# A change to a kernel

A Trainium2 kernel in raw Bass. Each change is traced through the code before it is run; then its result is given, and at the end why.

## The inputs

From the reference program:

~~~python
D_MODEL = 2048
BATCH = 1
SEQ = 512
DEPTH = 2
N_MIXERS = 2
ROPE_THETA = 500000.0
NORM_EPS = 1e-6
BLOCK = 128
POS_OFFSET_MAX = 1024
NEG_INF = -1e30
MLA_HEADS = 16
MLA_Q_RANK = 512
MLA_KV_RANK = 512
MLA_NOPE = 128
MLA_ROPE = 64
MLA_V = 128
MLA_WIDTH = MLA_HEADS * MLA_V
MLA_IN = MLA_Q_RANK + MLA_KV_RANK + MLA_ROPE + MLA_WIDTH
SWA_Q_HEADS = 32
SWA_KV_HEADS = 4
SWA_GROUP = SWA_Q_HEADS // SWA_KV_HEADS
SWA_HEAD_DIM = 64
SWA_WINDOW = 128
SWA_ROPE_DIM = SWA_HEAD_DIM // 4
SWA_WIDTH = SWA_Q_HEADS * SWA_HEAD_DIM
SWA_KV_WIDTH = SWA_KV_HEADS * SWA_HEAD_DIM
SWA_IN = SWA_WIDTH + 2 * SWA_KV_WIDTH + SWA_WIDTH
N_MLA = (DEPTH + 1) // 2
N_SWA = DEPTH // 2
DEPTH_2 = 1
CHUNK = 64
D_MIX = D_MODEL
SB_WIDTH = D_MIX // 2
LRU_WIDTH = D_MIX - SB_WIDTH
SB_HEAD_DIM = 128
SB_HEADS = SB_WIDTH // SB_HEAD_DIM
LRU_BLOCKS = 8
LRU_BLOCK_DIM = LRU_WIDTH // LRU_BLOCKS
CONV_WIDTH = 4
LRU_C = 8.0
Q_BLOCK = 128
EPS = 1e-6
D_IN = 4 * SB_WIDTH + 2 * LRU_WIDTH
def setup_inputs(seed=0):
    out = dict(first_inputs(seed))
    for name, value in second_inputs(seed + 1).items():
        if name != "x":
            out[name + "_2"] = value
    return out
def setup_inputs(seed=0):
    import zlib
    import numpy as np
    out = dict(_drawn_inputs(seed))
    spreads = {}
    factors = {'layer_norm': 3.785,
     'mla_q_norm': 8.0,
     'mla_kv_norm': 7.579,
     'swa_sinks': 6.419,
     'norm_gain_2': 5.326,
     'q_norm_gain_2': 8.0,
     'k_norm_gain_2': 8.0,
     'conv_b_2': 9.647,
     'lru_b_a_2': 64.0,
     'lru_b_x_2': 64.0}
    for name, (base, spread) in spreads.items():
        noise = np.random.default_rng([zlib.crc32(name.encode()), seed]).standard_normal(out[name].shape)
        drawn = base * np.exp(spread * noise) if base else spread * noise
        out[name] = __import__('jax').numpy.asarray(drawn.astype(out[name].dtype))
    for name, factor in factors.items():
        out[name] = (out[name] * factor).astype(out[name].dtype)
    return out
~~~

## The kernel

This version passes the check below. Parts that the changes do not touch are left out, as marked.

~~~python
from contextlib import ExitStack
import numpy as np
import concourse.bass as bass
from concourse import mybir
from concourse.alu_op_type import AluOpType as ALU
F32 = mybir.dt.float32
F32R = mybir.dt.float32r
I32 = mybir.dt.int32
ACT = mybir.ActivationFunctionType
AX = mybir.AxisListType
P = 128
S = 512
D = 2048
KC = D // P
# ... lines 15 to 18 left out
H1, R1, NOPE, ROPE1, V1 = 16, 512, 128, 64, 128
# ... lines 20 to 22 left out
H2, KV2, HD2, ROPE2 = 32, 4, 64, 16
PAIRS = H2 // 2
# ... lines 25 to 31 left out
PIECE = 512
# ... lines 33 to 35 left out
GATHER = 2 * 7 * P
# ... lines 37 to 40 left out
PHASES = {"load": (1, 0, 0), "in": (1, 1, 9), "mla": (H1 + 1, H1, 2), "out1": (KC // 2 - 1, KC // 2, 2),
# ... lines 42 to 47 left out
    at = 0
# ... lines 49 to 62 left out
BEFORE = {1: ("mla", H1, 0), 2: ("swa", PAIRS, 1), 3: ("stick", H3, 5)}
# ... lines 64 to 66 left out
X_GROUPS = [(0, 1), (1, 2), (2, 4), (4, 8), (8, 12), (12, 16)]
STICK_TILES = [4, 5, 0, 1, 2, 3]
STEPS = {
# ... lines 70 to 101 left out
    "norm2": {
        "A": "hi0 hi1 hi2 hi3 hi4 hi5 hi6 hi7 hi8 hi9 hi10 hi11 sq0 hi12 hi13 hi14 hi15 sq1".split(),
        "V": "lo0 lo1 lo2 lo3 lo4 lo5 lo6 lo7 lo8 lo9 lo10 lo11 x0 x1 lo12 lo13 lo14 lo15".split(),
        "G": "sum0 sum1".split(),
# ... lines 106 to 108 left out
        "A": "root dup k_hi0 k_hi1 kd_hi0 kd_hi1 kd_hi2 kd_hi3 v_hi0 v_hi1".split(),
        "V": ("rstd ev0 k_lo0 ev1 k_lo1 ev2 k_sin0 k_cos0 kr0 kd_lo0 k_sin1 k_cos1 kr1 kd_lo1 k_sin2 k_cos2 kr2 "
              "kd_lo2 k_sin3 k_cos3 kr3 kd_lo3 ev3 scale v_lo0 v_lo1").split(),
    },
    "swa": {
# ... lines 114 to 121 stand in the diff
    "out2": {
        "A": "sq0 sq_f0 sq1 sq_f1".split(),
        "V": "x0 x1".split(),
        "G": "sum0 sum_f0 sum1 sum_f1".split(),
    },
# ... lines 127 to 155 left out
        for phase, (bodies, _, _) in PHASES.items():
# ... lines 157 to 165 left out
        self.eng, self.me, self.sems, self.steps = eng, me, sems, steps
# ... lines 167 to 172 left out
    def at(self, step, body=None, phase=None):
        return (self.sems[step[0]],
                self.steps.value(phase or self.name, step, self.i if body is None else body))
    def did(self, step, rest=False):
        n = self.names.index(step)
        assert n >= self.count, (self.name, self.me, step, self.names[self.count:])
        done = len(self.names) if rest else n + 1
        up = self.skipped + done - self.count
        self.count, self.skipped = done, 0
        return self.sems[self.me], up
def lin(const, per, i):
    return const + i * per if per and not (isinstance(i, int) and i == 0) else const
def first_pieces(phases):
    at, found = 0, []
    for name, (_, units, tiles) in PHASES.items():
# ... lines 188 to 193 left out
    def __init__(self, phase, i, k=0, odd=None):
        at = 0
        for name, (_, units, tiles) in PHASES.items():
# ... lines 197 to 199 left out
        self.phase, self.i, self.k = phase, i, k
        self.per, self.at = PHASES[phase][2], at + k
# ... lines 202 to 212 left out
        if self.phase in OUTPUTS and not (isinstance(self.i, int) and self.i == 0) or self.at < 2:
# ... lines 214 to 235 left out
        if self.phase in OUTPUTS and isinstance(self.i, int) and self.i == 1:
            return self.base() + PIECES * (self.k + 1)
        if self.phase in OUTPUTS and not (isinstance(self.i, int) and self.i == 0):
            return lin(self.base() + 2 * PIECES - 1 + self.k - SPLIT, PIECES * self.per, self.i)
        if self.phase in ("kv", "stick") and self.k == 0 and (self.per == 0 or isinstance(self.i, int) and self.i == 0):
# ... lines 241 to 280 left out
def build(nc, x, positions, sinks, params, consts, w, out):
# ... lines 282 to 285 left out
    with ExitStack() as ctx:
        def sb(name, shape, dt=F32, scope=ctx):
            return scope.enter_context(nc.sbuf_tensor(name, shape, dt))
        turned, gathered = sb("turned", [P, GATHER]), sb("gathered", [P, GATHER])
        sb("below", [P, 256])
        with ExitStack() as scope:
            y_whole = sb("y_whole", [P, KC, S], F32, scope)
# ... lines 293 to 301 left out
        square = sb("square", [P, 2, S])
        root = sb("root", [P, S])
        with ExitStack() as scope:
            xT = sb("xT", [P, KC, S], F32, scope)
# ... lines 306 to 310 left out
        with ExitStack() as scope:
# ... lines 312 to 325 left out
            gate, th = square[:, 0, :], root
# ... lines 327 to 333 left out
            q_cos, q_sin, qr, kn = square[:, 1, :], prob[:, 0:S], prob[:, S:2 * S], prob[:, 0:S]
            k_sum, k_low, kt_hi, kt_lo = angle, early_b[0:ROPE1, :], q_stack_a, qn_lo
        with ExitStack() as scope:
# ... lines 337 to 341 left out
            s_y_low, s_y_sum = sb("s_y_low", [P, 2, S], F32, scope), sb("s_y_sum", [P, S], F32, scope)
            pairk_hi, pairk_lo = sb("pairk_hi", [P, S], F32R, scope), sb("pairk_lo", [P, S], F32R, scope)
            s_sinks = sb("s_sinks", [P, 2, H2], F32, scope)
            s_q, s_q_a, s_q_b = sb("s_q", [P, S], F32, scope), sb("s_q_a", [P, S], F32R, scope), sb("s_q_b", [P, S], F32R, scope)
            s_prob = sb("s_prob", [P, 2, 2 * S], F32, scope)
            s_pT_hi, s_pT_lo = sb("s_pT_hi", [P, 2 * 7 * P], F32R, scope), sb("s_pT_lo", [P, 2 * 7 * P], F32R, scope)
            s_y = sb("s_y", [P, 2, S], F32, scope)
# ... lines 349 to 352 left out
            s_gate, s_spin, s_th = square[:, 0, :], square[:, 1, :], root
# ... lines 354 to 377 left out
        pp = [ctx.enter_context(nc.psum_tensor(f"pp{i}", [P, S], F32)) for i in range(2)]
# ... lines 379 to 387 left out
        s_lru, s_ylru, s_dcon, s_pos, s_scon, s_par, s_const, s_spill, s_ystore, s_xfirst, s_out = (
            sem(n) for n in ("lru_weights", "y_lru_stored", "d_const", "pos", "s_const", "params", "const", "x_spilled", "y_stored", "x_first", "out"))
        s_xload = [sem(f"x_loaded{n}") for n in range(2)]
        s_yhi, s_yhi_g, s_ylo_g, s_ylo_v = sem("y_hi"), sem("y_hi_gpsimd"), sem("y_lo_gpsimd"), sem("y_lo_vector")
        s_turned = [sem(f"gathered_half{half}") for half in range(2)]
        s_first = [[sem(f"first{k}_{p}") for p in range(PIECES)] for k in range(2)]
        s_x = [sem(f"x{n}") for n in range(len(X_GROUPS))]
# ... lines 395 to 418 left out
            if tile.phase == "mla" and k == 1:
# ... lines 420 to 442 left out
        def load_piece(eng, tile, p):
            piece = slice(p * PIECE, (p + 1) * PIECE)
            eng.dma_start(raw[:, tile.slot, piece], w["mla_w_in_first"][tile.k, :, piece]).then_inc(s_first[tile.k][p], 16)
        def load_tile(eng, tile):
            if tile.has(RAW):
                eng.wait_ge(s_lo, tile.raw_free())
            for dst, src, s in weight_dmas(tile):
                eng.dma_start(dst, src).then_inc(s, 16)
        def raw_piece(tile, p):
            r = raw[:, tile.slot, :]
            if tile.phase == "mla" and tile.k == 1:
# ... lines 454 to 461 left out
            chunks = r[:, p * PIECE:(p + 1) * PIECE].rearrange("p (c n) -> p c n", n=P)
            return chunks[:, :, ROPE1:P] if stacked(tile, p) else chunks
        def split(buf, tile, p):
            n = 2 * V1 if tile.phase == "mla" and tile.k == 1 and tile.odd and p in VALUES else P
            return buf[:, tile.piece_slot(p), :].rearrange("p (c n) -> p c n", n=n)
        def hi(q, tile, p):
            if tile.at < 2:
                q.eng.wait_ge(s_first[tile.at][p], 16)
            elif p == 0:
                q.eng.wait_ge(s_raw[tile.slot], tile.loaded())
                if tile.phase == "mla" and tile.k == 1:
                    q.eng.wait_ge(s_ukv, lin(32, 32, tile.i))
            if tile.has(SPLIT // PIECES):
                q.eng.wait_ge(s_used, tile.slot_free(p))
            dst = split(w_hi, tile, p)
            if stacked(tile, p):
                dst = dst[:, :, 0:ROPE1]
            q.eng.activation(dst, raw_piece(tile, p), ACT.Copy).then_inc(s_hi, tile.ups(p))
        def lo(q, tile, p):
# ... lines 481 to 484 left out
            q.eng.tensor_tensor(dst, raw_piece(tile, p), high, ALU.subtract).then_inc(s_lo, tile.ups(p))
# ... lines 486 to 496 left out
        def multiply(q, tile, p, psum, a_hi, a_lo, chunk, start, stop, before=lambda chunk: None,
                     chunks=range(PIECE // P), counted=1):
# ... lines 499 to 509 left out
        def multiply_tile(q, tile, psum, before=lambda chunk: None):
# ... lines 511 to 514 left out
        def copy_hi(q, out, in_, step, scale=1.0, rest=False):
            q.eng.activation(out, in_, ACT.Copy if isinstance(scale, float) else ACT.Identity,
                             scale=scale).then_inc(*q.did(step, rest))
        def sub_lo(q, out, in_, hi_part, step):
            q.eng.tensor_tensor(out, in_, hi_part.bitcast(F32), ALU.subtract).then_inc(*q.did(step))
# ... lines 520 to 523 left out
        def loop(eng, a, b, step=1):
            return eng.Fori(a, b, step)
        def x_arrived(q, j):
            for n, (a, _) in enumerate(X_GROUPS):
                if a == j:
# ... lines 529 to 549 stand in the diff
            for k in range(2, 9):
                load_tile(eng, Tile("in", 0, k))
            attention_dmas(q, "mla", 1)
            output_dmas(q, 1, "kv")
            q.body("norm2", 0)
            spill(q, 1)
            for k in range(2, 4):
                load_tile(eng, Tile("kv", 0, k))
            eng.wait_ge(s_spill, 64)
            q.eng.wait_ge(*q.at(f"A.hi{KC - 1}"))
            q.eng.wait_ge(*q.at(f"V.lo{KC - 1}"))
# ... lines 561 to 566 left out
            q.eng.wait_ge(*q.at(f"A.hi{KC - 1}"))
            q.eng.wait_ge(*q.at(f"V.lo{KC - 1}"))
# ... lines 569 to 571 left out
        def spill(q, n):
            for part in range(4):
                if part == 3:
                    q.eng.wait_ge(*q.at("V.x1", phase=f"norm{n + 1}", body=0))
                else:
                    q.eng.wait_ge(*q.at("V.x1", phase=f"out{n}", body=2 * part + 1))
                q.eng.dma_start(x_dram[4 * part:4 * part + 4].rearrange("c p s -> p c s"),
                                xT[:, 4 * part:4 * part + 4, :]).then_inc(s_spill, 16)
        def store_y(q, phase, body, tile_at):
            q.eng.wait_ge(*q.at("V.y" if phase == "mla" else "V.y_prev", body=body, phase=phase))
            q.eng.dma_start(y_dram[tile_at], (y_out if phase == "mla" else s_y)[:, 0, :]).then_inc(s_ystore, 16)
        def load_y(q, n, part):
            attention, units, last = BEFORE[n]
# ... lines 585 to 591 stand in the diff
            def gather(i):
                q.eng.wait_ge(*q.at("V.turned", body=i, phase=phase))
                if phase == "mla":
                    gather_dmas(q, SLOTS, SYNC_BANDS)
                else:
                    gather_dmas(q, PAIR_SLOTS, range(QUADS))
            def unit(i, store, odd=None, turned=True):
                for k in range(tiles):
                    load_tile(q.eng, Tile(phase, i, k, odd))
                    if k == 0 and turned:
                        gather(i - 1)
                if store:
                    store_y(q, phase, i - 1, i - (2 if phase == "mla" else 3))
            unit(0, False, turned=False)
            unit(1, False, turned=False)
            if phase == "mla":
                with loop(q.eng, 2, units - 1, 2) as i:
                    unit(i, True, False)
                    unit(i + 1, True, True)
            else:
# ... lines 612 to 626 stand in the diff
                q.eng.wait_ge(*q.at("T.s0", body=units, phase=phase))
                q.eng.dma_start(s_sinks[:, 0, :], sinks.to_broadcast([P, H2])).then_inc(s_pos, 16)
        def stick_dmas(q):
            units = PHASES["stick"][1]
            def lru_weights(i):
                if not (isinstance(i, int) and i == 0):
# ... lines 633 to 635 left out
            def store(i, attention, lru):
                if attention:
                    q.eng.wait_ge(*q.at("V.y", body=i, phase="stick"))
                    q.eng.dma_start(y_dram[i - 1 + H3], d_y[:, 0, :]).then_inc(s_ystore, 16)
# ... lines 640 to 642 left out
            def unit(i, attention, lru):
# ... lines 644 to 650 left out
                for k in range(2, 6):
                    if k == 5 and not first:
                        q.eng.wait_ge(*q.at("V.turned", body=i, phase="stick"))
# ... lines 654 to 660 left out
            q.eng.wait_ge(*q.at("V.y_lru", body=units - 1, phase="stick"))
# ... lines 662 to 666 left out
        def output_dmas(q, n, after):
# ... lines 668 to 676 left out
            q.eng.dma_start(xT[:, 0:2, :], old_x(0, 2)).then_inc(s_xfirst, 16)
            q.eng.dma_start(xT[:, 2:KC // 2, :], old_x(2, KC // 2)).then_inc(s_xload[0], 16)
            units = PHASES[phase][1]
            def unit(i):
                for k in range(2):
                    load_tile(q.eng, Tile(phase, i, k))
                if isinstance(i, int) and i == 2:
                    q.eng.dma_start(xT[:, KC // 2:KC, :], old_x(KC // 2, KC)).then_inc(s_xload[1], 16)
# ... lines 685 to 690 left out
            if n < LAYERS:
                for k in range(2):
                    load_tile(q.eng, Tile(after, 0, k))
            if n == LAYERS:
                store_out(q, units - 2)
                store_out(q, units - 1)
                q.eng.wait_ge(s_out, 16 * 2 * units)
                q.eng.wait_ge(s_spill, 16 * 4 * (n - 1))
        def store_out(q, i):
            for k in range(2):
                q.eng.wait_ge(*q.at(f"V.x{k}", i, "out3"))
# ... lines 702 to 707 stand in the diff
                    copy_hi(q, act_hi[:, j, :], xT[:, j, :], f"hi{j}", g("g1", j))
            q.eng.wait_ge(*q.at("G.zero"))
            q.eng.activation(square[:, 1, 0:1], acc[:, 0:1], ACT.Copy)
            q.eng.wait_ge(s_par, 16)
            x_hi((0,))
            for part in range(4):
                hi(q, Tile("in", 0, 0), part)
                x_hi(range(4 * part if part else 1, 4 * part + 4))
                hi(q, Tile("in", 0, 1), part)
            for n in range(2 * PIECES):
                hi(q, Tile("in", 0, 2 + n // PIECES), n % PIECES)
                squared(q, 2 * n)
                squared(q, 2 * n + 1)
        def squared(q, j):
            q.eng.wait_ge(*q.at(f"V.lo{j}"))
            q.eng.activation(xT[:, j, :], xT[:, j, :], ACT.Square).then_inc(*q.did(f"sq{j}"))
        def load_V(q):
            q.body("load", 0)
            def x_lo(chunks):
                for j in chunks:
                    q.eng.wait_ge(*q.at(f"A.hi{j}"))
                    q.eng.scalar_tensor_tensor(act_lo[:, j, :], xT[:, j, :], g("g1", j), act_hi[:, j, :].bitcast(F32),
                                               ALU.mult, ALU.subtract).then_inc(*q.did(f"lo{j}"))
# ... lines 731 to 746 left out
        def sum_V(q, j):
# ... lines 748 to 752 left out
            q.eng.tensor_tensor(acc[:, :], xT[:, 0, :] if j == 1 else acc[:, :], xT[:, j, :],
                                ALU.add).then_inc(*q.did(f"sum{j}"))
# ... lines 755 to 757 left out
        def angle_V(q, n, psum, freq, arg, tmp, turns, phase):
# ... lines 759 to 765 left out
            q.eng.tensor_scalar(tmp, arg, turns, magic, ALU.add, ALU.add).then_inc(*q.did(f"a{n}1"))
            q.eng.wait_ge(*q.at(f"{q.me}.a{n}1"))
            q.eng.tensor_scalar(tmp, tmp, -magic, None, ALU.add).then_inc(*q.did(f"a{n}2"))
# ... lines 769 to 771 left out
            q.eng.scalar_tensor_tensor(arg, tmp, -c1, arg, ALU.mult, ALU.add).then_inc(*q.did(f"a{n}4"))
            q.eng.wait_ge(*q.at(f"{q.me}.a{n}4"))
            q.eng.scalar_tensor_tensor(arg, tmp, -c2, arg, ALU.mult, ALU.add).then_inc(*q.did(f"a{n}5"))
            q.eng.wait_ge(*q.at(f"{q.me}.a{n}5"))
            q.eng.scalar_tensor_tensor(arg, tmp, -c3, arg, ALU.mult, ALU.add).then_inc(*q.did(f"a{n}6"))
            q.eng.wait_ge(*q.at(f"{q.me}.a{n}6"))
            q.eng.tensor_scalar(arg, arg, phase, 3.14159250, ALU.add, ALU.min).then_inc(*q.did(f"a{n}7"))
# ... lines 779 to 976 left out
            gate_tile, up = Tile("mla", i, 0), Tile("mla", i, 1, odd)
# ... lines 978 to 1072 left out
        def mla_A(q, i, proj, attn, nxt, odd):
# ... lines 1074 to 1078 left out
            def next_hi(p):
                if nxt:
                    hi(q, nxt, p)
# ... lines 1082 to 1146 left out
        def mla_V(q, i, proj, attn, nxt, odd):
            q.body("mla", i)
            gate_tile, up = Tile("mla", i, 0), Tile("mla", i, 1, odd)
# ... lines 1150 to 1152 left out
            def next_lo(p):
                if nxt:
                    lo(q, nxt, p)
# ... lines 1156 to 1187 left out
            def turned_lo(b):
                if not proj:
                    q.eng.wait_ge(*q.at(f"A.pt_hi{b if b > 1 else 0}"))
                    sub_lo(q, query_block(pT_lo, b), PT_BANK[b][:, 0:(b + 1) * P].rearrange("p (j n) -> p j n", n=P),
                           query_block(pT_hi, b), f"pt_lo{b}")
# ... lines 1193 to 1201 left out
            if proj:
                multiplied(q, gate_tile)
                q.eng.tensor_tensor(gate, pp[0][:, :], rstd[:, :], ALU.mult).then_inc(*q.did("gate"))
            next_lo(3)
            if proj and odd:
                for b in range(NB):
                    if b % 2 == 0:
                        q.eng.wait_ge(*q.at(f"A.v_hi{b + 1}"))
                    q.eng.scalar_tensor_tensor(v_lo[:, b, :], ps[b // 2][:, b % 2 * 2 * V1:(b % 2 + 1) * 2 * V1],
                                               rstd_tok[:, NB + b:NB + b + 1], v_hi[:, b, :].bitcast(F32),
                                               ALU.mult, ALU.subtract).then_inc(*q.did(f"v_lo{b}"))
            elif proj:
# ... lines 1214 to 1216 left out
                q.eng.tensor_tensor(q_cos, pp[1][:, :], rope_table[:, :], ALU.mult).then_inc(*q.did("q_cos"))
                for n in range(4):
                    to, of = slice(n * HALF, (n + 1) * HALF), slice((n ^ 1) * HALF, ((n ^ 1) + 1) * HALF)
                    q.eng.tensor_tensor(q_sin[to, :], pp[1][of, :], rope_sin[of, :], ALU.mult).then_inc(*q.did(f"q_sin{n}"))
                q.eng.wait_ge(*q.at("V.q_sin3"))
                q.eng.tensor_tensor(qr, q_cos, q_sin, ALU.add).then_inc(*q.did("qr"))
            if proj:
                multiplied(q, up, up_piece_of(up, KN))
                if not odd:
                    q.eng.wait_ge(*q.at("V.qr"))
# ... lines 1227 to 1236 left out
            if attn:
                q.eng.wait_ge(*q.at("T.pv"))
                if proj and (not isinstance(i, int) or i >= 2):
                    q.eng.wait_ge(s_ystore, lin(0, 16, i))
# ... lines 1241 to 1244 left out
            if proj:
                q.eng.wait_ge(*q.at("A.tanh"))
                if attn:
                    q.eng.wait_ge(*q.at("V.y"))
                q.eng.scalar_tensor_tensor(y_out[:, 1, :], th[:, :], 1.0, gate, ALU.add, ALU.mult).then_inc(*q.did("silu"))
        def pipelined(q, body, phase, after, lookahead=True):
            units = PHASES[phase][1]
# ... lines 1252 to 1264 left out
        def in_pairs(q, body, *after):
# ... lines 1266 to 1269 left out
            with loop(q.eng, 2, H1 - 3, 2) as i:
                unit(i, False, Tile("mla", i + 1, 0))
                unit(i + 1, True, Tile("mla", i + 2, 0))
            unit(H1 - 2, False, Tile("mla", H1 - 1, 0))
            unit(H1 - 1, True, *after or (None,))
            body(q, H1, False, True, *((None,) if after else ()), False)
        def y_chunk(n, j):
            if n == LAYERS and j < H3:
                return y_lru[:, j, :] if j < H3 - 1 else d_y[:, 1, :]
            return y_whole[:, j, :]
        def y_hi(q, n, chunks):
            for j in chunks:
# ... lines 1282 to 1287 stand in the diff
                    if j % 4 == 0:
                        q.eng.wait_ge(s_used, Tile("stick", H3 - 1, GS).used(j // 4))
                elif j % 4 == 0 or n == LAYERS and j == Y_WHOLE_GPSIMD.stop:
                    q.eng.wait_ge(s_yload[j // 4], 16 * (n if j // 4 != 1 else min(n, 2)))
                if n == LAYERS and j in Y_WHOLE_GPSIMD:
                    q.eng.tensor_copy(act_hi[:, j, :], y_chunk(n, j)).then_inc(s_yhi_g, 1)
                else:
                    q.eng.activation(act_hi[:, j, :], y_chunk(n, j), ACT.Copy).then_inc(s_yhi, 1)
        def y_lo(q, n, chunks):
            for j in chunks:
                if n == LAYERS and j in Y_WHOLE_GPSIMD:
                    q.eng.wait_ge(s_yhi_g, Y_WHOLE_GPSIMD.index(j) + 1)
                else:
                    earlier = len(Y_WHOLE_GPSIMD) if n == LAYERS and j >= Y_WHOLE_GPSIMD.stop else 0
                    q.eng.wait_ge(s_yhi, KC * (n - 1) + j - earlier + 1)
                q.eng.tensor_tensor(act_lo[:, j, :], y_chunk(n, j), act_hi[:, j, :].bitcast(F32),
                                    ALU.subtract).then_inc(s_ylo_g if j in Y_GPSIMD[n] else s_ylo_v, 1)
        def y_split(q, n, j):
# ... lines 1306 to 1308 left out
            else:
                by_vector = [m for m in range(KC) if m not in Y_GPSIMD[n]]
                q.eng.wait_ge(s_ylo_v, KC * (n - 1) - before + by_vector.index(j) + 1)
        def early_output(q, n, a, b, chunks=range(PIECE // P), counted=1):
# ... lines 1313 to 1318 left out
        def by_turns(q, phase, i, before, a=0):
# ... lines 1320 to 1341 left out
        def output_A(q, n):
            phase, units = f"out{n}", PHASES[f"out{n}"][1]
# ... lines 1344 to 1371 left out
        def output_V(q, n):
            phase, units = f"out{n}", PHASES[f"out{n}"][1]
# ... lines 1374 to 1438 left out
        def last_unit_A(q, n, after):
            def chunks(part):
# ... lines 1441 to 1457 left out
        def last_unit_V(q, n, after):
            def chunks(part):
# ... lines 1460 to 1618 left out
        def swa_T(q, i, proj, attn):
            q.body("swa", i)
            q_tile, gate_tile = Tile("swa", i, 0), Tile("swa", i, 1)
            def piece(tile, p, psum):
                if proj:
                    multiply(q, tile, p, psum, act_hi, act_lo, 4 * p, p == 0, p == PIECES - 1)
            def scores(h, half):
                if attn:
# ... lines 1627 to 1631 left out
                    m.then_inc(*q.did(f"s{h}{half}", rest=h == 1 and half == 1 and isinstance(i, int) and i == 1))
            def turn(h):
                if not proj:
                    if h == 0:
                        q.eng.wait_ge(*q.at("V.y_prev"))
# ... lines 1637 to 1645 left out
            def pv_prev():
                if not attn or (isinstance(i, int) and i == 1):
                    return
                q.eng.wait_ge(*q.at("V.lo_prev"))
                q.eng.wait_ge(*q.at("G.pair", i - 1))
                for half, parts in enumerate((((0, 0, 0, 2), (1, 2, 1, 1)), ((2, 4, 0, 2), (1, 3, 0, 1), (3, 6, 1, 1)))):
# ... lines 1652 to 1658 left out
                    m.then_inc(*q.did(f"pv_prev{half}", rest=half == 1 and proj))
            def pv():
                if not proj:
                    q.eng.wait_ge(*q.at("V.pt_lo11"))
                    q.eng.wait_ge(*q.at("G.pair", i))
                    hi_, lo_ = (pT[:, :].rearrange("p (h n) -> p h n", h=2) for pT in (s_pT_hi, s_pT_lo))
                    for half, parts in enumerate((((0, 0, 0, 2), (1, 2, 1, 1)), ((2, 5, 0, 2), (1, 3, 0, 1), (3, 4, 1, 1)))):
# ... lines 1666 to 1672 left out
                        m.then_inc(*q.did(f"pv{half}", rest=half == 1 and not proj))
            if attn:
                q.eng.wait_ge(*q.at("V.q_lo1", i - 1))
# ... lines 1676 to 1680 left out
            if attn:
                piece(q_tile, 0, pp[0])
                piece(q_tile, 1, pp[0])
            piece(q_tile, 2, pp[0])
            if not proj:
# ... lines 1686 to 1693 stand in the diff
            turn(0)
            if not proj:
                early_output(q, 2, 4, 5, range(2, 4))
            turn(1)
            if not attn:
                q.eng.wait_ge(*q.at("V.v_lo1", phase="kv", body=0))
            elif proj:
                q.eng.wait_ge(*q.at("V.gate"))
            piece(gate_tile, 0, pp[1])
            piece(gate_tile, 1, pp[1])
# ... lines 1704 to 1706 left out
            if not attn:
                q.eng.wait_ge(*q.at("T.v1", phase="kv", body=0))
                q.eng.sem_inc(*q.did("pv1"))
# ... lines 1710 to 1713 left out
        def swa_A(q, i, proj, attn, nxt):
            q.body("swa", i)
            ends = nxt and nxt.phase == "out2"
# ... lines 1717 to 1719 left out
            def next_hi(p):
                if nxt:
                    hi(q, nxt, p)
# ... lines 1723 to 1733 left out
            def low_rows(half):
                if not proj:
                    q.eng.wait_ge(*q.at(f"T.pv{half}"))
                    q.eng.activation(s_y_low[0:HD2, half, :], SUM_BANK[half][HD2:P, :], ACT.Copy).then_inc(*q.did(f"y_low{half}"))
# ... lines 1738 to 1744 left out
            def low_prev(half):
                if attn and (not isinstance(i, int) or i >= 2):
                    q.eng.wait_ge(*q.at(f"T.pv_prev{half}"))
                    q.eng.activation(s_y_low[0:HD2, half, :], PAIR_BANK[half][HD2:P, :], ACT.Copy).then_inc(*q.did(f"low_prev{half}"))
            def gathered_hi():
                if attn and proj:
                    for half in range(2):
                        q.eng.wait_ge(s_turned[half], lin(8 * QUADS * QUADS * (H1 - 1), 8 * QUADS * QUADS, i))
                    copy_hi(q, s_pT_hi[:, :], gathered[:, :], "turned_hi", rest=True)
            def turned_hi(h, half):
# ... lines 1755 to 1763 stand in the diff
            if not proj:
                hi(q, Tile("out2", 0, 1), 1)
            weights(1, 0)
            weights(1, 1)
            sink(1)
            if not proj:
                y_hi(q, 2, range(8, 12))
                hi(q, Tile("out2", 0, 1), 2)
# ... lines 1772 to 1775 left out
            if attn:
                q.eng.wait_ge(*q.at("V.gate"))
                q.eng.activation(s_th[:, :], s_gate, ACT.Tanh, scale=0.5).then_inc(*q.did("tanh"))
            this_hi(2)
            low_prev(0)
            low_prev(1)
# ... lines 1782 to 1806 stand in the diff
        def swa_V(q, i, proj, attn, nxt):
            q.body("swa", i)
            q_tile, gate_tile = Tile("swa", i, 0), Tile("swa", i, 1)
            def this_lo(p):
                if proj:
                    lo(q, gate_tile, p)
            def next_lo(p):
                if nxt:
                    lo(q, nxt, p)
            def maxima(h, half):
                if attn:
                    if half == 0:
# ... lines 1819 to 1821 left out
                        q.eng.wait_ge(*q.at(("V.gate", "V.minus01")[h]))
                        q.eng.sem_inc(*q.did(f"ready{h}"))
# ... lines 1824 to 1829 left out
            def inverse(h):
                if attn:
                    q.eng.wait_ge(*q.at(f"A.sink{h}"))
                    q.eng.tensor_tensor(s_total[:, h, :], s_total[:, h, :], s_sinkexp[:, h, :], ALU.add).then_inc(*q.did(f"sum{h}"))
                    q.eng.wait_ge(*q.at(f"V.sum{h}"))
                    q.eng.reciprocal(s_inv[:, h, :], s_total[:, h, :]).then_inc(*q.did(f"inv{h}"))
            def turned_lo(h, half):
                if not proj:
                    q.eng.wait_ge(*q.at(f"A.pt_hi{h}{half}"))
                    sub_lo(q, turned_blocks(s_pT_lo, h, half), TURNED[h][half][:, half * P:], turned_blocks(s_pT_hi, h, half),
                           f"pt_lo{h}{half}")
            def first_lo(p):
                if not proj:
                    lo(q, Tile("out2", 0, 1), p)
            if not proj:
# ... lines 1845 to 1853 stand in the diff
                    to = s_y_sum[h * HD2:(h + 1) * HD2, half * 2 * P:(half + 1) * 2 * P]
                    q.eng.tensor_tensor(to.rearrange("p (b a n) -> p b a n", b=2, a=QUADS), head_tokens(PAIR_BANK[half][0:HD2, :], h),
                                        head_tokens(s_y_low[0:HD2, half, :], h), ALU.add).then_inc(*q.did(f"sum_prev{half}{h}"))
# ... lines 1857 to 1869 stand in the diff
                y_lo(q, 2, range(8, 12))
            first_lo(2)
            if attn and proj:
                for h in range(2):
                    q.eng.wait_ge(*q.at(f"A.norm{h}"))
                    m = turn_pair(q, h)
                    if h == 0:
                        this_lo(0)
                m.then_inc(*q.did("turned"))
# ... lines 1879 to 1902 stand in the diff
                    q.eng.wait_ge(*q.at("V.q_lo1", i - 1))
                q.eng.tensor_tensor(s_q[:, :], pp[0][:, :], s_cos[:, :], ALU.mult).then_inc(*q.did("q_cos"))
                q.eng.stream_shuffle(s_spin, pp[0][:, :], PARTNER).then_inc(*q.did("q_turn"))
                q.eng.wait_ge(*q.at("V.q_turn"))
# ... lines 1907 to 1912 stand in the diff
                    for h in range(2):
                        from_ = slice(h * 2 * P, (h + 1) * 2 * P)
# ... lines 1915 to 1932 stand in the diff
            q.body("swa", i)
            prev = attn and not (isinstance(i, int) and i == 1)
            if attn:
                if prev:
                    q.eng.wait_ge(*q.at("A.sink1", i - 1))
# ... lines 1938 to 2034 left out
        def stick_T(q, i, proj, attn):
            q.body("stick", i)
            def piece(k, p, psum):
                if proj:
                    multiply(q, Tile("stick", i, k), p, psum, act_hi, act_lo, 4 * p, p == 0, p == PIECES - 1)
# ... lines 2040 to 2256 left out
        def stick_V(q, i, proj, attn, nxt):
# ... lines 2258 to 2265 left out
            def turned_lo(b):
                if not proj:
                    moved = "_e" if b > 1 and not proj else ""
                    q.eng.wait_ge(*q.at(f"A.pt_hi{b if b > 1 else 0}{moved}"))
                    sub_lo(q, query_block(d_pT_lo, b), turned_bank(b, proj)[:, 0:(b + 1) * P].rearrange("p (j n) -> p j n", n=P),
                           query_block(d_pT_hi, b), f"pt_lo{b}{moved}")
# ... lines 2272 to 2281 left out
                q.eng.tensor_tensor(d_gate, pp[1][:, :], rstd[:, :], ALU.mult).then_inc(*q.did("gate"))
# ... lines 2283 to 2369 left out
            if attn:
                q.eng.wait_ge(*q.at("T.pv"))
                if proj:
                    q.eng.wait_ge(s_ystore, lin(16 * (H1 + PAIRS - 2), 16, i))
# ... lines 2374 to 2384 left out
            if proj:
# ... lines 2386 to 2389 left out
                q.eng.scalar_tensor_tensor(d_thl[:, :], d_gl[:, :], 1.0, d_thl[:, :], ALU.add, ALU.mult).then_inc(*q.did("m2"))
                q.eng.scalar_tensor_tensor(d_i[:, :], d_i[:, :], 1.0, d_xc[:, :], ALU.add, ALU.mult).then_inc(*q.did("ix"))
# ... lines 2392 to 2395 left out
                q.eng.tensor_tensor_scan(d_gl[:, :], d_a[:, :], d_i[:, :], 0.0, ALU.mult, ALU.add).then_inc(*q.did("h"))
                q.eng.wait_ge(*q.at("V.h"))
                if attn:
                    q.eng.wait_ge(s_ylru, lin(0, 16, i))
# ... lines 2400 to 2447 left out
        def _(eng):
            q = Program(eng, "A", sems, steps)
            load_A(q)
            in_A(q)
            in_pairs(q, mla_A, Tile("out1", 0, 0))
            y_hi(q, 1, range(12, KC))
            output_A(q, 1)
# ... lines 2455 to 2461 stand in the diff
            y_hi(q, 3, range(KC - 1, KC))
            output_A(q, 3)
        @block.vector
        def _(eng):
            q = Program(eng, "V", sems, steps)
            load_V(q)
            in_V(q)
            in_pairs(q, mla_V, Tile("out1", 0, 0))
            y_lo(q, 1, range(12, KC))
            output_V(q, 1)
# ... lines 2472 to 2478 stand in the diff
            y_lo(q, 3, range(KC - 1, KC))
            output_V(q, 3)
        @block.gpsimd
        def _(eng):
# ... lines 2483 to 2486 left out
            y_lo(q, 1, Y_GPSIMD[1])
# ... lines 2488 to 2528 left out
~~~

## The check

Each version is built for the chip and then run in the instruction-level simulator with its race detector on. The run must end, and the outputs must be finite and agree with the reference within bounds. A version can fail by a data race, a semaphore race, a deadlock, NaN or inf, wrong values, a read of memory that it has not written, or a refusal by the build. The simulator fills memory that was never written with NaN and refuses most reads of bytes that still belong to an earlier tile. The race detector takes semaphore waits and drains, with what follows from them, as order. Queue order serves between TensorE's matmuls and transposes, except in the row-tile case below; on another engine it does not order a compute instruction's write after an earlier compute instruction's read, whatever the distance. It also counts as data races, when nothing orders them, two engines on one PSUM bank and 32-partition quadrant, reads included; two matmuls from different row tiles of one tiling mode into one bank and quadrant; and two Pool instructions in which different Q7 cores both read or both write the same 16 partitions, the cores being counted from each operand's start partition. A wait on an engine's compute instruction covers its earlier compute instructions. Most reads of SBUF or PSUM bytes last written under another tensor's name are refused, padding included.

## Change 1, to the kernel above

~~~diff
--- before.py
+++ after.py
@@ -114,8 +114,8 @@
         "T": "s00 s01 s10 s11 pv_prev0 pv_prev1 t00 t01 t10 t11 pv0 pv1".split(),
         "A": ("exp00 exp01 exp02 exp03 sink0 exp10 exp11 exp12 exp13 sink1 norm0 norm1 tanh low_prev0 low_prev1 pt_hi00 "
               "pt_hi01 pt_hi10 pt_hi11 q_hi0 q_hi1 turned_hi y_low0 y_low1").split(),
-        "V": ("gate ready0 minus00 minus01 ready1 minus10 minus11 lo_prev sum0 inv0 sum1 inv1 turned sum_prev00 sum_prev01 "
-              "sum_prev10 sum_prev11 y_prev silu pt_lo00 pt_lo01 pt_lo10 pt_lo11 q_cos q_turn q_sin qr q_lo0 q_lo1 "
+        "V": ("gate ready0 minus00 minus01 ready1 minus10 minus11 sum0 inv0 lo_prev sum1 inv1 turned q_cos q_turn q_sin qr "
+              "q_lo0 q_lo1 sum_prev00 sum_prev01 sum_prev10 sum_prev11 y_prev silu pt_lo00 pt_lo01 pt_lo10 pt_lo11 "
               "y_sum00 y_sum01 y_sum10 y_sum11 y").split(),
         "G": "sink keys pair".split(),
     },
@@ -529,21 +529,19 @@
                     q.eng.wait_ge(s_x[n], 16)
         def x_chunks(a, b):
             return x.rearrange("(c p) s -> p c s", p=P)[:, a:b, :]
+        def load_x(eng, n):
+            a, b = X_GROUPS[n]
+            eng.dma_start(xT[:, a:b, :], x_chunks(a, b)).then_inc(s_x[n], 16)
         def sync_program(eng):
             q = Program(eng, "S", sems, steps)
             eng.sem_inc(s_ystore, 16)
-            def load_x(n):
-                a, b = X_GROUPS[n]
-                eng.dma_start(xT[:, a:b, :], x_chunks(a, b)).then_inc(s_x[n], 16)
-            load_x(0)
             eng.dma_start(par[:, :], params).then_inc(s_par, 16)
             load_piece(eng, Tile("in", 0, 0), 0)
-            load_x(1)
-            load_x(2)
+            load_x(eng, 2)
             load_piece(eng, Tile("in", 0, 1), 0)
             for part in range(1, PIECES):
                 load_piece(eng, Tile("in", 0, 0), part)
-                load_x(part + 2)
+                load_x(eng, part + 2)
                 load_piece(eng, Tile("in", 0, 1), part)
             eng.dma_start(con[:, :], consts[:, 0:NCON]).then_inc(s_const, 16)
             eng.dma_start(pos_i, positions.to_broadcast([P, S])).then_inc(s_const, 16)
@@ -585,7 +583,7 @@
             stores = sum(BEFORE[m][1] - 1 for m in range(1, n)) + (4 * part + 4 if n < 3 and part < 3 else units - 1)
             q.eng.wait_ge(s_ystore, 16 + 16 * stores)
             q.eng.wait_ge(s_used, Tile(attention, units - 1, last).used(part))
-            chunks = slice(4 * part, min(4 * part + 4, KC - 1))
+            chunks = slice(4 * part, min(4 * part + 4, KC - 2 if n == 2 else KC - 1))
             q.eng.dma_start(y_whole[:, chunks, :], y_dram[chunks].rearrange("c p s -> p c s")).then_inc(s_yload[part], 16)
         def attention_dmas(q, phase, n):
             units, tiles = PHASES[phase][1:]
@@ -612,15 +610,17 @@
                 unit(2, False)
                 with loop(q.eng, 3, units) as i:
                     unit(i, True)
-            for k in range(2):
-                load_tile(q.eng, Tile(f"out{n}", 0, k))
-                if k == 0:
-                    gather(units - 1)
-            if phase == "swa":
+            load_tile(q.eng, Tile(f"out{n}", 0, 0))
+            gather(units - 1)
+            if phase == "mla":
+                load_tile(q.eng, Tile(f"out{n}", 0, 1))
+                for part in range(3):
+                    load_y(q, n, part)
+                store_y(q, phase, units - 1, units - 2)
+            else:
                 store_y(q, phase, units - 1, units - 3)
-            for part in range(0 if phase == "mla" else 2, 3):
-                load_y(q, n, part)
-            store_y(q, phase, units - 1 if phase == "mla" else units, units - 2)
+                q.eng.sem_inc(s_ystore, 16)
+                load_y(q, n, 2)
             if n == 1:
                 q.eng.wait_ge(*q.at("V.qn_lo", body=units - 1, phase=phase))
                 q.eng.dma_start(s_pos_i, positions.to_broadcast([P, S])).then_inc(s_pos, 16)
@@ -702,6 +702,8 @@
                 q.eng.dma_start(out[bass.ds((i * 2 + k) * P, P), :], x_new(i)[:, k, :]).then_inc(s_out, 16)
         def load_A(q):
             q.body("load", 0)
+            load_x(q.eng, 0)
+            load_x(q.eng, 1)
             def x_hi(chunks):
                 for j in chunks:
                     x_arrived(q, j)
@@ -1282,6 +1284,8 @@
                 if j == KC - 1:
                     attention, units, _ = BEFORE[n]
                     q.eng.wait_ge(*q.at("V.y", phase=attention, body=units))
+                elif n == 2 and j == KC - 2:
+                    q.eng.wait_ge(*q.at("V.y_prev", phase="swa", body=PAIRS))
                 elif n == LAYERS and j < H3:
                     if j == 0:
                         q.eng.wait_ge(s_yload[0], 16 * n)
@@ -1686,8 +1690,8 @@
                 early_output(q, 2, 0, 1)
                 q.eng.wait_ge(*q.at("V.gate"))
                 early_output(q, 2, 1, 3)
+            piece(q_tile, 3, pp[0])
             pv_prev()
-            piece(q_tile, 3, pp[0])
             if not proj:
                 early_output(q, 2, 3, 4)
                 early_output(q, 2, 4, 5, range(0, 2))
@@ -1755,9 +1759,6 @@
                 if not proj:
                     q.eng.wait_ge(*q.at(f"T.t{h}{half}"))
                     copy_hi(q, turned_blocks(s_pT_hi, h, half), TURNED[h][half][:, half * P:], f"pt_hi{h}{half}")
-            if not proj:
-                y_hi(q, 2, range(4, 8))
-                hi(q, Tile("out2", 0, 1), 0)
             weights(0, 0)
             weights(0, 1)
             sink(0)
@@ -1782,25 +1783,30 @@
             this_hi(3)
             if not proj:
                 hi(q, Tile("out2", 0, 1), PIECES - 1)
+                y_hi(q, 2, range(12, KC - 1))
             turned_hi(0, 0)
             turned_hi(0, 1)
             turned_hi(1, 0)
             turned_hi(1, 1)
-            next_hi(0)
-            next_hi(1)
-            if ends:
-                load_y(q, 2, 0)
-                load_y(q, 2, 1)
             if proj:
                 q.eng.wait_ge(*q.at("V.qr"))
                 copy_hi(q, s_q_a[0:HD2, :], s_q[0:HD2, :], "q_hi0")
                 copy_hi(q, s_q_b[HD2:P, :], s_q[HD2:P, :], "q_hi1", rest=not attn)
             low_rows(0)
             low_rows(1)
+            next_hi(0)
+            if ends:
+                load_y(q, 2, 0)
+                load_tile(q.eng, Tile("out2", 0, 1))
+            next_hi(1)
+            if ends:
+                load_y(q, 2, 1)
             next_hi(2)
             if ends:
                 next_hi(3)
                 y_hi(q, 2, range(0, 4))
+                hi(q, Tile("out2", 0, 1), 0)
+                y_hi(q, 2, range(4, 8))
             gathered_hi()
             if not ends:
                 next_hi(3)
@@ -1845,9 +1851,12 @@
                 y_lo(q, 2, range(0, 2))
             if attn:
                 multiplied(q, Tile("swa", i - 1, 1))
+                if not isinstance(i, int) or i >= 2:
+                    q.eng.wait_ge(*q.at("V.silu", i - 1))
                 q.eng.tensor_tensor(s_gate, pp[1][:, :], rstd[:, :], ALU.mult).then_inc(*q.did("gate"))
             if not proj:
                 y_lo(q, 2, range(2, 4))
+            first_lo(0)
             def sum_prev(half):
                 q.eng.wait_ge(*q.at(f"A.low_prev{half}"))
                 for h in range(2):
@@ -1857,13 +1866,12 @@
             prev = attn and (not isinstance(i, int) or i >= 2)
             maxima(0, 0)
             maxima(0, 1)
-            first_lo(0)
             maxima(1, 0)
             maxima(1, 1)
+            inverse(0)
             if prev:
                 q.eng.wait_ge(*q.at("A.turned_hi", i - 1))
                 sub_lo(q, s_pT_lo[:, :], gathered[:, :], s_pT_hi[:, :], "lo_prev")
-            inverse(0)
             inverse(1)
             first_lo(1)
             if not proj:
@@ -1879,24 +1887,6 @@
             else:
                 this_lo(0)
             this_lo(1)
-            if prev:
-                sum_prev(0)
-                sum_prev(1)
-                q.eng.wait_ge(s_ystore, lin(16 * (H1 - 2), 16, i))
-                q.eng.wait_ge(*q.at("V.sum_prev11"))
-                q.eng.scalar_tensor_tensor(s_y[:, 0, :], s_y_sum[:, :], 0.5, s_y[:, 1, :], ALU.mult, ALU.mult).then_inc(*q.did("y_prev"))
-                q.eng.wait_ge(*q.at("V.y_prev"))
-            if attn:
-                q.eng.wait_ge(*q.at("A.tanh"))
-                q.eng.scalar_tensor_tensor(s_y[:, 1, :], s_th[:, :], 1.0, s_gate, ALU.add, ALU.mult).then_inc(*q.did("silu"))
-            this_lo(2)
-            this_lo(3)
-            turned_lo(0, 0)
-            turned_lo(0, 1)
-            first_lo(3)
-            turned_lo(1, 0)
-            turned_lo(1, 1)
-            next_lo(0)
             if proj:
                 multiplied(q, q_tile)
                 if attn:
@@ -1907,6 +1897,34 @@
                 q.eng.tensor_tensor(s_spin, s_spin, s_sin[:, :], ALU.mult).then_inc(*q.did("q_sin"))
                 q.eng.wait_ge(*q.at("V.q_sin"))
                 q.eng.tensor_tensor(s_q[:, :], s_q[:, :], s_spin, ALU.add).then_inc(*q.did("qr"))
+            this_lo(2)
+            if proj:
+                q.eng.wait_ge(*q.at("A.q_hi0"))
+                sub_lo(q, s_q_a[HD2:P, :], s_q[0:HD2, :], s_q_a[0:HD2, :], "q_lo0")
+                q.eng.wait_ge(*q.at("A.q_hi1"))
+                q.eng.tensor_tensor(s_q_b[0:HD2, :], s_q[HD2:P, :], s_q_b[HD2:P, :].bitcast(F32),
+                                    ALU.subtract).then_inc(*q.did("q_lo1", rest=not attn))
+            this_lo(3)
+            if prev:
+                sum_prev(0)
+                sum_prev(1)
+                if proj:
+                    q.eng.wait_ge(s_ystore, lin(16 * (H1 - 2), 16, i))
+                q.eng.wait_ge(*q.at("V.sum_prev11"))
+                q.eng.scalar_tensor_tensor(s_y[:, 0, :] if proj else y_whole[:, KC - 2, :], s_y_sum[:, :], 0.5, s_y[:, 1, :],
+                                           ALU.mult, ALU.mult).then_inc(*q.did("y_prev"))
+                q.eng.wait_ge(*q.at("V.y_prev"))
+            if attn:
+                q.eng.wait_ge(*q.at("A.tanh"))
+                q.eng.scalar_tensor_tensor(s_y[:, 1, :], s_th[:, :], 1.0, s_gate, ALU.add,
+                                           ALU.mult).then_inc(*q.did("silu", rest=proj))
+            if not proj:
+                y_lo(q, 2, range(12, KC - 1))
+            turned_lo(0, 0)
+            turned_lo(0, 1)
+            first_lo(3)
+            turned_lo(1, 0)
+            turned_lo(1, 1)
             def sum_rows(half):
                 if not proj:
                     q.eng.wait_ge(*q.at(f"A.y_low{half}"))
@@ -1915,18 +1933,13 @@
                         q.eng.tensor_tensor(s_y_sum[h * HD2:(h + 1) * HD2, half * 2 * P:(half + 1) * 2 * P],
                                             SUM_BANK[half][0:HD2, from_], s_y_low[0:HD2, half, from_],
                                             ALU.add).then_inc(*q.did(f"y_sum{half}{h}"))
-            next_lo(1)
-            if proj:
-                q.eng.wait_ge(*q.at("A.q_hi0"))
-                sub_lo(q, s_q_a[HD2:P, :], s_q[0:HD2, :], s_q_a[0:HD2, :], "q_lo0")
-                q.eng.wait_ge(*q.at("A.q_hi1"))
-                q.eng.tensor_tensor(s_q_b[0:HD2, :], s_q[HD2:P, :], s_q_b[HD2:P, :].bitcast(F32),
-                                    ALU.subtract).then_inc(*q.did("q_lo1", rest=True))
             sum_rows(0)
             sum_rows(1)
             if not proj:
                 q.eng.wait_ge(*q.at("V.y_sum11"))
                 q.eng.scalar_tensor_tensor(last_y, s_y_sum[:, :], 0.5, s_y[:, 1, :], ALU.mult, ALU.mult).then_inc(*q.did("y"))
+            next_lo(0)
+            next_lo(1)
             next_lo(2)
             next_lo(3)
         def swa_G(q, i, proj, attn):
@@ -2455,7 +2468,7 @@
             norm2_A(q)
             kv_A(q)
             pipelined(q, swa_A, "swa", Tile("out2", 0, 0))
-            y_hi(q, 2, range(12, KC))
+            y_hi(q, 2, range(KC - 1, KC))
             output_A(q, 2)
             norm3_A(q)
             pipelined(q, stick_A, "stick", Tile("out3", 0, 0))
@@ -2472,7 +2485,7 @@
             norm2_V(q)
             kv_V(q)
             pipelined(q, swa_V, "swa", Tile("out2", 0, 0))
-            y_lo(q, 2, range(12, KC))
+            y_lo(q, 2, range(KC - 1, KC))
             output_V(q, 2)
             norm3_V(q)
             pipelined(q, stick_V, "stick", Tile("out3", 0, 0))
~~~

### Trace

1. Hunks in order.
 - STEPS["swa"]["V"]: `lo_prev` goes behind `inv0`; `q_cos`..`q_lo1` go before `sum_prev00`..`silu`.
 - `load_x` takes an engine. Groups 0 and 1 move to A (`s_x`, `xT`).
 - `load_y`: for n == 2 the last chunk group ends at 14 instead of 15.
 - `attention_dmas`: after swa, the last store becomes `sem_inc(s_ystore, 16)`, and out2 tile 1 is no longer loaded there.
 - `y_hi`: chunk 14 of n == 2 waits for `V.y_prev`, body 16.
 - swa_T: `piece(q_tile, 3)` comes before `pv_prev`.
 - swa_A: `y_hi` 4..7 and out2 tile 1 piece 0 move to body 15; `y_hi` 12..14 moves into body 16; the q splits come before `next_hi`; A loads out2 tile 1.
 - swa_V: q block moved up, `sum_prev`/`y_prev`/`silu` moved down, `next_lo` at the end, a new wait on `V.silu`, and `y_prev` of body 16 writes `y_whole[:, 14, :]`.
 - The calls after `pipelined` handle chunk 15 only.

2. Does `did` still see ascending names? Body 0 (proj, no attn) runs q_cos, q_turn, q_sin, qr, q_lo0, q_lo1 with `rest=not attn` true, so it fills the body. Body 1 runs gate..minus11, sum0, inv0, sum1, inv1, turned, the q steps, then silu with `rest=proj`. Body 8 adds lo_prev after inv0, and sum_prev and y_prev before silu, as listed. Body 16 has no turned or q steps, then runs sum_prev, y_prev, silu, pt_lo, y_sum, y. Each body ends complete, so no assertion fires and later values hold.

3. Store counts. `store_y` for swa waits on bodies 2..15 and writes tiles 0..13, which is 14 stores. The initial 16, 15 mla stores, 14 swa stores and the new 16 make 16 + 240 + 224 + 16 = 496. Part 3 of `load_y` asks 16 + 16 * (15 + 15) = 496, and stick body 1 asks 480 + 16 = 496. Both agree.

4. Can the early `sem_inc` satisfy a wait wrongly? It follows `V.y_prev` of body 15, which waited for 224 + 240 = 464, so every store but body 15's had landed. Parts 0, 1 and 2 ask 320, 384 and 448, all reached by then. Only 496 remains, and it needs both increments. Body 16 no longer waits on `s_ystore` because it leaves `s_y[:, 0, :]` alone.

5. Data of chunk 14: `y_prev` of body i belongs to pair i - 2, so body 16 yields pair 14. The DMA now covers 12 and 13 only, so it does not write chunk 14. `y_hi` waits for `V.y_prev`; `y_lo` waits for `s_yhi` 31. `s_yhi` counts assume ascending chunks: body 15 issues 0..7, body 16 issues 8..11 and 12..14, then 15 follows. V keeps the same order.

6. The T wait on `V.q_lo1`, i - 1, used to cover `sum_prev`; now it does not. Does `pv_prev` overwrite PAIR_BANK while V still reads it? `pv_prev` of body i waits for `V.lo_prev` of body i, and that wait covers V's earlier instructions, including `sum_prev` of i - 1. `s_pT_lo` is rewritten by `lo_prev` after V waited for `A.low_prev` of i - 1, hence for T's read. Whether scores share those banks is in omitted bank definitions. The printed `pv_prev` never waited for A's exp reads, which suggests separate banks, without proving it.

7. `s_gate` and `s_th`. `V.gate` of body i writes `s_gate` after the new wait on `V.silu`, i - 1; A's tanh read was waited for by silu. A's next tanh waits for `V.gate`, so silu's read of `s_th` is finished. `s_y[:, 1, :]` is written by silu after `V.y_prev`, and the read of silu by the next `y_prev` is covered by the same new wait.

8. `s_y_low`: `low_prev` of body i comes behind A's wait on `V.gate` of i, which covers `sum_prev` of i - 1. In body 16, `low_rows` waits for `T.pv`, T having waited for `V.pt_lo11`, after `sum_prev`. `s_y_sum` is overwritten by `sum_rows` after the wait on `V.y_prev`.

9. q operands: `q_cos` of body i waits for `V.q_lo1` of i - 1; `qr` is behind `V.q_sin`. `pp[0]` is rewritten by T only after `V.q_lo1`, which covers `q_turn`. `s_q_a` is rewritten after the maxima, hence after the scores have read it. `turned` is rewritten after `lo_prev`, which waited for `A.turned_hi` and so for the gather; the next gather into `gathered` waits for `V.turned`, behind `lo_prev`.

10. Is there a cycle in a middle body, i = 8? T does q pieces 0..3, then `pv_prev`. V reaches `lo_prev` after `inv0`, needing A's sink0 only. V's q block needs T's q pieces. A reaches `q_hi0` after `low_prev` and `this_hi(3)`; V's `this_lo(2)` needs `this_hi(2)`, earlier on A. T's gate pieces 2 and 3 then follow V's this_lo. No arrow comes back.

11. Body 15 on A: `load_tile(out2, 0, 1)` waits on `s_lo`. With the smallest ring of two slots that is gate tile 15, whose `this_lo(3)` needs `A.q_hi1`, already issued. `load_y(1)` needs gate piece 1, whose T wait is `V.gate`. `y_hi` 4..7 then closes, and `gathered_hi` needs only the sync gather, which precedes the loads of part 2.

12. Body 16: V needs `first_lo(1)`, `y_lo` 8..11 and `first_lo(2)` before `y_prev`; A issues all matching hi before norm and `low_prev`. T's turn waits for `V.y_prev`, after `pv_prev`. A's `y_hi(14)` needs `V.y_prev`, whose inputs precede it on A.

13. `y_hi(12)` now waits in body 16 for `s_yload[3]`, before `pt_hi`. The part 3 load is issued in omitted lines, probably of `output_dmas`. If something there waited for `V.y` first, this would hang; the printed condition asks only 496 and gate 15 piece 3. Both are met without body 16. Likewise, loads of 12 and 13 no longer trail `V.y_prev` of 16, and where y_whole lies relative to swa buffers is unprinted. Chunks 0..11 were already loaded while body 16 was live.

14. `load_x` on A: group 0 and 1 have their own `s_x[n]`, and `x_arrived` waits on them. A-issued DMAs are hardware-generated, and the Trainium skill page "DMA: Bandwidth & Descriptors" says the full count of 16 means landed, whichever queue issued it.

15. Weighing. No printed line opens a fault. The riskiest new access is V's write of `y_whole[:, 14, :]` with early `y_hi` 12..14, closed by the `V.y_prev` wait and the 14-chunk bound in `load_y`. The remaining doubt lies in the omitted `output_dmas` waits and memory placement. The forecast is a pass.

Verdict before the run: it passes the check (chance of passing: 72 in 100).

### Result

The version passed the check. It also gave the right result on a Trainium2 chip.

## Why change 1 passed

A near version failed with a data race:

~~~text
RaceCondition: Single-core race (core 0)
WRITE(square) without proper synchronization with prior op READ(square) which is DVE instruction #988, but this WRITE is only synchronized with DVE instructions through #987.
Prior Instruction I-8775 : DVE TensorScalarPtr out=[dt.float32@s_y_set+512:[[1024, 128], [1, 512]]] in=[dt.float32@root_set:[[512, 128], [1, 512]], 1, dt.float32@square_set:[[1024, 128], [1, 512]]] op0=AluOpType.add reverse0=False op1=AluOpType.mult reverse1=False apply_transpose=False is_tensor_scalar_addr=False is_scalar_tensor_tensor=True is_tensor_tensor_scan=False negate_second_output=False  update:S[vector_steps]+=15
[cut]
~~~

From that version to this one:

~~~diff
--- before.py
+++ after.py
@@ -1852,4 +1852,6 @@
             if attn:
                 multiplied(q, Tile("swa", i - 1, 1))
+                if not isinstance(i, int) or i >= 2:
+                    q.eng.wait_ge(*q.at("V.silu", i - 1))
                 q.eng.tensor_tensor(s_gate, pp[1][:, :], rstd[:, :], ALU.mult).then_inc(*q.did("gate"))
             if not proj:
~~~

The weakest place is the reuse of `s_gate`. In the kernel before the change, `silu` read it and then the q block ran. `q.eng.wait_ge(*q.at("V.q_turn"))` in that block covered `silu` before the next body's `gate` write. The change moves `silu` behind the q block, so in a proj body no later Vector wait covers it. The line that keeps it right is `q.eng.wait_ge(*q.at("V.silu", i - 1))` before `gate`. Body 0 has no `silu`, hence the guard `i >= 2`.

The near version lacks only that wait. Its prior read takes `root` and `square` and writes `s_y` at offset 512, which is `silu`. Its `+=15` fits body 1: five skipped steps (`sum_prev` four times, `y_prev`), `silu` itself, and nine filled by `rest=proj`. The message names `square` as what is written and says that order reaches only #987, one short of the read, #988. The writer is cut off; it is likely body 2's `gate`.

The deciding rule comes from the check's text and the message: Vector queue order does not order a write after an earlier read. A wait does.

The trace in hindsight. The forecast was right. Step 7 decided it: it found the new wait on `V.silu` and the buffers it guards, though the last step ranked chunk 14 as riskier. Step 6's "The printed `pv_prev` never waited for A's exp reads" holds for the kernel before the change, where `lo_prev` came before `inverse(0)`. It does not hold for the changed kernel: there `lo_prev` follows `inverse(0)`, which waits for `A.sink0`, so `exp00` to `exp03` are covered, while no printed wait covers head 1's. Its inference of separate banks was a guess. The counts 496, 464, 320, 384, 448 and 31 recount correctly. Steps 6, 11 and 13 leaned on left-out lines: banks, ring size, and the part 3 load with the placement of `y_whole`. The pass settles these for the simulator, and the chip run gave the right result.

To carry over. When a Vector step is moved behind the block whose self-waits used to cover it, look for a wait that covers its reads before the next loop body overwrites the same buffer.
